# A change to a kernel

A Trainium2 kernel in raw Bass. Each change is traced through the code before it is run; then its result is given, and at the end why.

## The inputs

From the reference program:

~~~python
D_MODEL = 1024
BATCH = 1
SEQ = 512
DEPTH = 2
N_MIXERS = 2
NORM_EPS = 1e-6
MLA_HEADS = 8
MLA_Q_LORA = 384
MLA_KV_LORA = 256
MLA_NOPE = 128
MLA_ROPE = 64
MLA_V = 128
ROPE_THETA = 10000.0
ATTN_QBLOCK = 128
HG_HEADS = 8
HG_DK = D_MODEL // HG_HEADS
HG_DV = D_MODEL // HG_HEADS
HG_CHUNK = 64
PEER_HEADS = 8
PEER_NKEYS = 128
PEER_EXPERTS = PEER_NKEYS * PEER_NKEYS
PEER_QDIM = 256
PEER_HALF = PEER_QDIM // 2
PEER_TOPK = 16
PEER_TBLOCK = 128
kernel_name = 'hybrid_mla_hgrn2_peer'
_drawn_inputs = setup_inputs
def setup_inputs(seed: int = 0) -> dict:
    key = jax.random.key(seed)
    ks = jax.random.split(key, 20)
    n_a = (DEPTH + N_MIXERS - 1) // N_MIXERS
    n_b = DEPTH // N_MIXERS
    F = HG_HEADS * HG_DK
    E = HG_HEADS * HG_DV
    def nrm(k, shape, scale):
        return jax.random.normal(k, shape, jnp.float32) * scale
    def gain(k, shape):
        return 1.0 + 0.02 * jax.random.normal(k, shape, jnp.float32)
    return {
        'x': nrm(ks[0], (BATCH, SEQ, D_MODEL), 1.0),
        'positions': jnp.broadcast_to(jnp.arange(SEQ, dtype=jnp.int32), (BATCH, SEQ)),
        'ln_mix': gain(ks[1], (DEPTH, D_MODEL)),
        'ln_ffn': gain(ks[2], (DEPTH, D_MODEL)),
        'ln_final': gain(ks[3], (D_MODEL,)),
        'mla_w_in': nrm(ks[4], (n_a, D_MODEL, MLA_Q_LORA + MLA_KV_LORA + MLA_ROPE), D_MODEL ** -0.5),
        'mla_q_norm': gain(ks[5], (n_a, MLA_Q_LORA)),
        'mla_w_q_up': nrm(ks[6], (n_a, MLA_Q_LORA, MLA_HEADS * (MLA_NOPE + MLA_ROPE)), MLA_Q_LORA ** -0.5),
        'mla_kv_norm': gain(ks[7], (n_a, MLA_KV_LORA)),
        'mla_w_kv_up': nrm(ks[8], (n_a, MLA_KV_LORA, MLA_HEADS * (MLA_NOPE + MLA_V)), MLA_KV_LORA ** -0.5),
        'mla_w_out': nrm(ks[9], (n_a, MLA_HEADS * MLA_V, D_MODEL), (MLA_HEADS * MLA_V) ** -0.5),
        'hg_w_in': nrm(ks[10], (n_b, D_MODEL, 2 * F + 2 * E), D_MODEL ** -0.5),
        'hg_lb': nrm(ks[11], (DEPTH, F), 0.5),
        'hg_out_norm': gain(ks[12], (n_b, E)),
        'hg_w_out': nrm(ks[13], (n_b, E, D_MODEL), E ** -0.5),
        'peer_w_q': nrm(ks[14], (DEPTH, D_MODEL, PEER_HEADS * PEER_QDIM), D_MODEL ** -0.5),
        'peer_sub_keys': nrm(ks[15], (DEPTH, PEER_HEADS, 2, PEER_NKEYS, PEER_HALF), PEER_HALF ** -0.5),
        'peer_u': nrm(ks[16], (DEPTH, PEER_EXPERTS, D_MODEL), D_MODEL ** -0.5),
        'peer_v': nrm(ks[17], (DEPTH, PEER_EXPERTS, D_MODEL), (PEER_HEADS * PEER_TOPK) ** -0.5),
    }
def setup_inputs(seed=0):
    import zlib
    import numpy as np
    out = dict(_drawn_inputs(seed))
    spreads = {}
    factors = {'ln_mix': 3.158,
     'ln_ffn': 41.147,
     'ln_final': 9.027,
     'mla_q_norm': 8.0,
     'mla_kv_norm': 8.0,
     'hg_out_norm': 18.052}
    for name, (base, spread) in spreads.items():
        noise = np.random.default_rng([zlib.crc32(name.encode()), seed]).standard_normal(out[name].shape)
        drawn = base * np.exp(spread * noise) if base else spread * noise
        out[name] = __import__('jax').numpy.asarray(drawn.astype(out[name].dtype))
    for name, factor in factors.items():
        out[name] = (out[name] * factor).astype(out[name].dtype)
    return out
~~~

## The kernel

This version passes the check below. Parts that the changes do not touch are left out, as marked.

~~~python
from contextlib import ExitStack
import numpy as np
import concourse.bass as bass
from concourse import mybir
ALU = mybir.AluOpType
ACT = mybir.ActivationFunctionType
AX = mybir.AxisListType
F32 = mybir.dt.float32
F32R = mybir.dt.float32r
BF16 = mybir.dt.bfloat16
F16 = mybir.dt.float16
I32 = mybir.dt.int32
U32 = mybir.dt.uint32
P = 128
SEQ, DM = 512, 1024
TT = SEQ // P
KC = DM // P
HEADS = 8
EPS = 1e-6
Q_LORA, KV_LORA, NOPE, ROPE = 384, 256, 128, 64
QC, VC = Q_LORA // P, KV_LORA // P
Q_TILES = HEADS + HEADS * ROPE // P
PARTNER = [lane ^ 16 for lane in range(32)]
ATT_SCALE = float(NOPE + ROPE) ** -0.5
THETA = 10000.0
# ... lines 26 to 31 stand in the diff
SMALLEST_F = 2.0 ** -63
INV_2PI = 1.0 / (2.0 * np.pi)
ROUNDER = 12582912.0
TWO_PI = [6.28125, 0.0019350051879882812]
TWO_PI.append(2.0 * np.pi - TWO_PI[0] - TWO_PI[1])
PI_BELOW = 3.1415925
RING = 4
APART = 2
AFTER_VALUES = (TT - 1, *range(TT - 1))
GF = 4
GG = NKEYS // GF
DENSE_T = TT - 1
D = DENSE_T * P
FAR = TT - 1
QUADS = D // 4
HALF_QUADS = 8
HALF_TOK = 4 * HALF_QUADS
HALVES = QUADS // HALF_QUADS
ROWS = 6
EARLY_ROWS = 4
FIRST_GATHER = 12
FIRST_DVE_LOW = 36
ROUTES_AT = 38
FIRST_QUAD, END_QUAD = 41, 118
FAR_STEPS = NKEYS - 6
STREAM = [("z", 6), ("q_up", 5), ("k_up", 2), ("v_up", 2), ("mla_out", 8),
          ("pq0", 16), ("u0", NKEYS), ("v0", NKEYS),
          ("hg_q", 8), ("hg_f", 8), ("hg_i", 8), ("hg_g", 8), ("hg_out", 8),
          ("pq1", 16), ("u1", NKEYS), ("v1", NKEYS)]
BASE, N_TILES = {}, 0
for _name, _n in STREAM:
    BASE[_name] = N_TILES
    N_TILES += _n
C_ID, C_ONE, C_IOTA, C_CAUSAL, C_INV, C_SGN, C_COLS = 0, 128, 256, 384, 512, 513, 514
G_NAMES = [("mix0", KC), ("ffn0", KC), ("mix1", KC), ("ffn1", KC), ("q", QC), ("kv", VC), ("out", KC),
           ("lb0", KC), ("lb1", KC)]
G_AT, G_COLS = {}, 0
for _name, _n in G_NAMES:
    G_AT[_name] = G_COLS
    G_COLS += _n
ARENA = 26304
M_LEVEL, M_IOTA, M_PAIR, M_COLS = SEQ, SEQ + 8 * P, SEQ + 9 * P, SEQ + 9 * P + 2 * TOPK
GATE_UNIT = 4096.0
def quads_before(tile):
    return QUADS * min(max(tile - FIRST_QUAD, 0), END_QUAD - FIRST_QUAD) // (END_QUAD - FIRST_QUAD)
def dots_before(tile):
    first = FIRST_DVE_LOW - RING + 1
    return HK * min(max(tile - first, 0), NKEYS - first) // (NKEYS - first)
def dots_done_by(count):
    return next(t for t in range(NKEYS) if dots_before(t + 1) >= count)
def low_by_dve(n):
    return any(BASE[f"u{k}"] + FIRST_DVE_LOW <= n < BASE[f"v{k}"] + NKEYS for k in range(2))
def adds_before(step):
    return min(HK * step // FAR_STEPS, HK)
def lows_before(n):
    return sum(not low_by_dve(k) for k in range(n)), sum(low_by_dve(k) for k in range(n))
class Banks:
    def __init__(self):
        self.bank, self.before, self.ready, self.frees = {}, {}, {}, {}
        self.signals = 0
        self.count = {"act": 0, "dve": 0, "exp": 0, "state": 0, "kd": 0, "sum": 0, "spread": 0, "gate": 0}
        self.turn, self.last = {}, {}
    def add(self, key, frees, tile=None, banks=tuple(range(8))):
        n = self.turn.get(banks, 0)
        self.turn[banks] = n + 1
        bank = self.bank[key] = banks[n % len(banks)]
        self.before[key] = self.last.get(bank)
        self.last[bank] = key
        if tile is None:
            self.signals += 1
            self.ready[key] = ("ps_ready", self.signals)
        else:
            self.ready[key] = ("tile_used", tile + 1)
        self.count[frees] += 1
        self.frees[key] = (frees, self.count[frees])
SPREAD_AT = {(5, 6): 0, (6, 3): 1, (6, 6): 2, (7, 3): 3}
ROOTS = [(0, 4), (4, 7), (7, 8)]
def gate_parts(h, p):
    n = 8 * h + p
    return (2, 1, 2, 1, 1, 1, 0, 0)[(n - 4) % 8] if 4 <= n < 8 * HEADS - 4 else 0
def gate_finished(n):
    return n // 8 if n % 8 == 5 else None
def recurrence():
    part = 0
    while part < KC:
        yield "gate", 0, part
        part += 1
    for n in range(8 * HEADS + 2):
        h, p = divmod(n, 8)
        if n < 8 * HEADS:
            if p == 1:
                yield "kd", h, 0
            yield "a", h, p
            if p == 3:
                yield "st", h, 0
            if (h, p) in SPREAD_AT:
                yield "spread", SPREAD_AT[h, p], 0
            for k in range(gate_parts(h, p)):
                yield "gate", part // KC, part % KC
                part += 1
        if n >= 2 and (n - 2) % 8 == 7:
            yield "values", (n - 2) // 8, 0
            yield "ho", (n - 2) // 8, 0
        if n % 8 == 0 and n >= 16:
            yield "hss", n // 8 - 2, 0
    yield "spread", 4, 0
    yield "project", 0, 0
    yield "hss", HEADS - 1, 0
    yield "spread", 5, 0
    yield "spread", 6, 0
    yield "project", 2, 0
    yield "spread", 7, 0
def plan():
    b = Banks()
    def norm(k):
        for c in range(KC):
            b.add(("xT", k, c), "dve")
    def eight(name, last_tile, frees, banks=tuple(range(8))):
        for n in range(8):
            b.add((name, n), frees, last_tile if n == 7 else None, banks)
    norm(0)
    for m in range(6):
        b.add(("z", m), "dve" if m == 5 else "act", BASE["z"] + m)
        if m in (3, 5):
            b.add(("zss", m // 5), "sum")
    for m in range(Q_TILES):
        end = 3 * m + 2
        last = end % 8 == 7 or m == Q_TILES - 1
        b.add(("q_up", m), "act" if m < HEADS else "dve", BASE["q_up"] + end // 8 if last else None)
    for m in range(8):
        end = 2 * m + 1
        b.add(("k_up", m), "act", BASE["k_up"] + end // 8 if end % 8 == 7 else None)
    for n in range(8):
        b.add(("v_up", n), "act", BASE["v_up"] + VC - 1 if n == 7 else None, (3, 4, 5, 6, 7))
        if n == 1:
            for k in range(AHEAD):
                b.add(("s", k), "exp", None, (0, 1, 2, 3))
    for n in range(AHEAD, 4 * HEADS + AHEAD + 1):
        if n < 4 * HEADS:
            b.add(("s", n), "exp", None, (0, 1, 2, 3))
        if AHEAD <= n < 4 * HEADS + AHEAD:
            b.add(("pT", n - AHEAD), "act", None, (4, 5))
        if n > AHEAD and (n - AHEAD) % 4 == 0:
            b.add(("o", (n - AHEAD) // 4 - 1), "dve", None, (6, 7))
    eight("mla_out", BASE["mla_out"] + 7, "dve")
    def peer(layer):
        norm(2 * layer + 1)
        for n in range(17):
            if n < 16:
                b.add((f"pq{layer}", n), "act", BASE[f"pq{layer}"] + n)
            if n >= 1:
                b.add((f"sc{layer}", n - 1), "act")
        for n in range(2 * DENSE_T):
            b.add((f"v{layer}", n), "dve", BASE[f"v{layer}"] + NKEYS - 1 if n == 2 * DENSE_T - 1 else None,
                  (4, 5, 6, 7, 0, 1))
    peer(0)
    norm(2)
    for n in range(8):
        b.add(("hg_q", n), "act", BASE["hg_q"] + n)
    for n in range(8):
        b.add(("hg_f", n), "act", BASE["hg_f"] + n)
    eight("hg_i", BASE["hg_i"] + 7, "act", (2, 3, 6, 0, 1, 4, 5, 7))
    for what, h, p in recurrence():
        if what == "a":
            b.add(("a", h, p), "dve", None, (0, 1))
        elif what == "gate":
            if p == 0:
                b.add(("hg_g", h), "gate", BASE["hg_g"] + h, (6,))
        elif what not in ("values", "project"):
            b.add((what, h), *{"spread": ("spread", None, (4,)), "kd": ("kd", None, (4,)), "st": ("state", None, (5,)),
                               "ho": ("act", None, (7,)), "hss": ("sum", None, (5,))}[what])
    eight("hg_out", BASE["hg_out"] + 7, "dve", (0, 1, 2, 3, 6, 7, 5, 4))
    peer(1)
    return b
def model(nc, x, pos, consts, masks, gains, fgain, frows, mla_t, hg_t, pq_t, keys_t, u_t, u_rows, v_t, out):
    jobs = plan()
    ctx = ExitStack()
    with ctx:
        def sb(name, shape, dt=F32):
            return ctx.enter_context(nc.sbuf_tensor(name, shape, dt))
        sems = {}
        def sem(name):
            if name not in sems:
                sems[name] = ctx.enter_context(nc.semaphore(name))
            return sems[name]
        acts_dram = nc.dram_tensor("acts_dram", [NKEYS, P, D], F32, kind="Internal").ap()
        gates_dram = nc.dram_tensor("gates_dram", [GG, P, HALVES, GF, HALF_TOK], F32, kind="Internal").ap()
        PS = ctx.enter_context(nc.psum_tensor("PS", [P, 8, 512], F32))
        w_raw = sb("w_raw", [P, RING, 1024])
        w_hi = sb("w_hi", [P, RING, 1024], F32R)
        w_lo = sb("w_lo", [P, RING, 1024], F32R)
        x_hi = sb("x_hi", [P, KC, SEQ], F32R)
        x_lo = sb("x_lo", [P, KC, SEQ], F32R)
        resid = sb("resid", [P, TT, DM])
        const = sb("const", [P, C_COLS])
        mask_bits = sb("mask_bits", [P, M_COLS], mybir.dt.uint16)
        mask = mask_bits[:, :].bitcast(BF16)
        gain = sb("gain", [P, G_COLS])
        stat = sb("stat", [P, 16])
        arena = sb("arena", [P, ARENA])
        row_top, row_rec, row_bias, row_sum = (
            [stat[:, AHEAD * n + k:AHEAD * n + k + 1] for k in range(AHEAD)] for n in range(4))
        ident = const[:, C_ID:C_ID + P]
        ones = const[:, C_ONE:C_ONE + P]
        iota = const[:, C_IOTA:C_IOTA + P]
        causal = const[:, C_CAUSAL:C_CAUSAL + P]
        keep = mask[:, 0:SEQ]
        iota_pairs = mask[:, M_IOTA:M_PAIR].rearrange("p (e w) -> p e w", w=2)
        pair16 = mask[:, M_PAIR:M_COLS].rearrange("p (a w) -> p a w", w=2)
        level_mask = [mask[:, SEQ + P * n:SEQ + P * (n + 1)] for n in range(8)]
        def f32(ap):
            return ap.bitcast(F32)
        def cut(offset, *shape):
            n = int(np.prod(shape))
            ap = arena[:, offset:offset + n]
            if len(shape) == 1:
                return ap
            names = "abcd"[:len(shape)]
            return ap.rearrange(f"p ({' '.join(names)}) -> p {' '.join(names)}", **dict(zip(names, shape)))
        zT = cut(0, 5, SEQ)
        cosT, sinT = cut(3584, SEQ), cut(4096, SEQ)
        tmp = cut(4608, 4, SEQ)
        qn, kn = cut(6656, HEADS, SEQ), cut(10752, HEADS, SEQ)
        qr, kr = cut(14848, 4, SEQ), cut(16896, SEQ)
        vtok = cut(17408, TT, DM)
        pT = cut(21504, 2, TT, SEQ)
        prob = cut(0, AHEAD, SEQ)
        posi = tmp[:, 1, :].bitcast(I32)
        scaled = cut(22176, TT, DM)
        act_st = cut(0, RING, D)
# ... lines 262 to 321 left out
        def tile_order(k):
            return AFTER_VALUES if k in (2, 4) else tuple(range(TT))
# ... lines 324 to 332 left out
        def was_freed(eng, key):
            frees, count = jobs.frees[key]
            eng.wait_ge(freed[frees], count)
        def wait_low(eng, n):
            by_pool, by_dve = lows_before(n)
            if low_by_dve(n):
                eng.wait_ge(dve_low, by_dve + 1)
            else:
                eng.wait_ge(pool_low, by_pool + 1)
# ... lines 342 to 366 left out
        def _(sp):
# ... lines 368 to 371 left out
            def load_range(name, count, first=0):
                tiles = blocks[name]
                for k in range(first, first + count):
# ... lines 375 to 383 left out
            def experts(layer):
# ... lines 385 to 387 left out
                was_freed(sp, ("mla_out", 7) if layer == 0 else ("hg_out", 7))
# ... lines 389 to 440 left out
        def _(pool):
            def lows(first, end):
                for n in range(first, end):
# ... lines 444 to 446 left out
            def gather(layer, first, end):
                for k in range(first, end):
# ... lines 449 to 493 left out
        def _(act):
# ... lines 495 to 527 left out
            def norm(k, last_tile=None):
                rstd_of_resid(k)
                if k == 0:
                    for n in range(2):
                        high(n, n, 0)
                    act.wait_ge(sem("gain_in"), 16)
                else:
                    for n in range(last_tile - APART + 1, last_tile + 1):
                        next_high(n)
                for c in range(KC):
                    g = G_AT[["mix0", "ffn0", "mix1", "ffn1"][k]] + c
                    ready(act, ("xT", k, c))
                    act.activation(x_hi[:, c, :], PSb(("xT", k, c)), ACT.Copy,
                                   scale=gain[:, g:g + 1]).then_inc(sem("x_high"), 1)
# ... lines 542 to 544 left out
            norm(0)
# ... lines 546 to 626 left out
            for n in range(8 - APART):
                next_high(BASE["mla_out"] + n)
            def experts(layer):
# ... lines 630 to 633 left out
                norm(2 * layer + 1, bq - 1)
# ... lines 635 to 677 left out
                for s in range(2 * NKEYS):
# ... lines 679 to 685 left out
                    if s < 2 * NKEYS - APART:
# ... lines 687 to 697 left out
            norm(2, BASE["v0"] + NKEYS - 1)
# ... lines 699 to 723 left out
            def decay(h):
                act.wait_ge(sem("cumulated"), h + 1)
                if h >= 2:
                    was_freed(act, ("st", h - 2))
# ... lines 728 to 746 left out
            def roots(b):
                first, last = ROOTS[b]
                was_freed(act, ("hss", last - 1))
                act.activation(root_sq[:, first:last, :], mean_sq[:, first:last, :], ACT.Sqrt)\
# ... lines 751 to 765 left out
            was_freed(act, ("hg_i", 1))
# ... lines 767 to 805 left out
            for n in range(8 - APART):
# ... lines 807 to 810 left out
        def _(dve):
# ... lines 812 to 832 left out
            def norm(k, name=None, scale=scale_rows):
                for i in range(TT + 1):
                    if i == 1 and k in (2, 4):
                        scale(k, 0)
                    if i < TT and (i or k not in (2, 4)):
                        if name is not None:
                            add_to_resid(name, tile_order(k)[i])
                        if i >= 2 or i == 1 and k not in (2, 4):
                            scale(k, i - 1)
                        mean_square(k, i)
                    if i == TT:
                        scale(k, i - 1)
                if scale is not scale_rows:
                    return
                for c in range(KC):
                    g = G_AT[["mix0", "ffn0", "mix1", "ffn1"][k]] + c
                    dve.wait_ge(sem("x_high"), KC * k + c + 1)
                    free(dve.scalar_tensor_tensor(x_lo[:, c, :], PSb(("xT", k, c)), gain[:, g:g + 1],
                                                  f32(x_hi[:, c, :]), ALU.mult, ALU.subtract),
                         ("xT", k, c))
            def add_to_resid(name, t):
# ... lines 854 to 857 left out
                was_freed(dve, (name, 2 * t + 1))
                dve.sem_inc(sem("resid_done"), 1)
            dve.memset(stat[:, 12:13], 1.0).then_inc(sem("one_made"), 1)
            norm(0)
# ... lines 862 to 887 left out
            def latent_mean(n):
# ... lines 889 to 891 left out
                was_freed(dve, ("zss", n))
                dve.sem_inc(sem("latent_mean"), 1)
            def scale_latents(n, ms):
                dve.wait_ge(sem("latent_root"), n + 1)
                chain(dve.reciprocal(tmp[:, n, :], tmp[:, n, :]))
                for m in ms:
                    was_freed(dve, ("z", m))
# ... lines 899 to 916 left out
            was_freed(dve, ("q_up", Q_TILES - 1))
            dve.sem_inc(sem("rotated"), 1)
            def row_max(n):
# ... lines 920 to 922 left out
                if n >= AHEAD:
                    was_freed(dve, ("s", n - AHEAD))
# ... lines 925 to 937 left out
            for n in range(4 * HEADS):
                w = (n % 4 + 1) * P
                was_freed(dve, ("s", n))
# ... lines 941 to 1006 left out
            def experts(layer):
                bu, bv = BASE[f"u{layer}"], BASE[f"v{layer}"]
                norm(2 * layer + 1, "mla_out" if layer == 0 else "hg_out")
                dve.wait_ge(sem("far_gain_in"), 16 * (layer + 1))
                dve.tensor_tensor(far_x, scaled[:, FAR, :], far_gain, ALU.mult).then_inc(sem("far_scaled"), 1)
                for n in range(16):
                    was_freed(dve, (f"sc{layer}", n))
# ... lines 1014 to 1124 left out
            norm(2, "v0")
            out_gain = gain[:, G_AT["out"]:G_AT["out"] + HEADS]
            chain(dve.tensor_scalar(out_gain, out_gain, 0.5, None, ALU.mult))
            for h in range(HEADS):
                was_freed(dve, ("hg_f", h))
# ... lines 1130 to 1154 left out
            def mask_level(n):
# ... lines 1156 to 1164 left out
                was_freed(dve, ("a", h, p - 1))
# ... lines 1166 to 1183 left out
            def gate_head(h):
                was_freed(dve, ("ho", h))
                was_freed(dve, ("hg_g", h))
# ... lines 1187 to 1197 left out
            def head_rstd(b):
                first, last = ROOTS[b]
                dve.wait_ge(sem("head_root"), b + 1)
                dve.reciprocal(rstd[:, first:last, :], root_sq[:, first:last, :]).then_inc(sem("head_rstd"), 1)
            def gated(h):
# ... lines 1203 to 1205 left out
                was_freed(dve, ("spread", h))
# ... lines 1207 to 1211 left out
            for n in range(8 * HEADS):
                h, k = divmod(n, 8)
                scale_level(n)
                if n >= 2:
                    mask_level(n - 2)
                if k == 3 and h >= 2:
                    head_mean(h - 2)
                if gate_finished(n) is not None:
                    gate_silu(gate_finished(n))
                if k == 6:
                    dve.wait_ge(sem("decay"), h + 1)
                    states(h)
                if k == 7:
                    if h >= 1:
                        gate_head(h - 1)
                    dve.wait_ge(sem("level_x"), (h + 1) * LEVELS)
                    dve.tensor_tensor(gq[:, h, :], gq[:, h, :], e_all[:, h % 2, :], ALU.mult)\
                       .then_inc(sem("q_decayed"), 1)
                if (h, k) == (5, 5):
                    head_rstd(0)
                if (h, k) in ((6, 1), (6, 6), (7, 1), (7, 6)):
                    gated({(6, 1): 0, (6, 6): 1, (7, 1): 2, (7, 6): 3}[h, k])
                if (h, k) in ((7, 1), (7, 3), (7, 5)):
                    gated_low(k // 2)
            mask_level(8 * HEADS - 2)
            mask_level(8 * HEADS - 1)
            gated_low(3)
            head_mean(6)
            head_rstd(1)
            gated(4)
            gate_head(7)
            head_mean(7)
            gated(5)
            gated_low(4)
            head_rstd(2)
            gated(6)
            gated_low(5)
            gated(7)
            gated_low(6)
            gated_low(7)
            experts(1)
            dve.wait_ge(sem("product_made"), 2 * NKEYS)
            dve.sem_inc(sem("final_free"), 1)
            def scale_final(k, i):
                t = tile_order(k)[i]
                if i == 0:
                    dve.wait_ge(sem("fgain_in"), 16)
                reciprocal_root(k, i)
                dve.scalar_tensor_tensor(final[:, t, :], resid[:, t, :], stat[:, t:t + 1], final_gain,
                                         ALU.mult, ALU.mult).then_inc(sem("final_made"), 1)
            norm(4, "v1", scale_final)
        @block.tensor
        def _(pe):
            def begin(key):
                if jobs.before[key] is not None:
                    was_freed(pe, jobs.before[key])
            def end(mm, key):
                return mm.then_inc(sem(jobs.ready[key][0]), 1)
            def three(ps, wh, wl, xh, xl, start, stop):
                pe.matmul(ps, wh, xh, start=start, stop=False)
                pe.matmul(ps, wh, xl, start=False, stop=False)
                return pe.matmul(ps, wl, xh, start=False, stop=stop)
            def across(ps, slot, normed=None, first=0, last=KC):
                cols = ps.shape[-1]
                for kc in range(first, last):
                    if normed is not None:
                        was_freed(pe, ("xT", normed, kc))
                    w = slice(kc * P, (kc + 1) * P)
                    mm = three(ps, w_hi[:, slot, w], w_lo[:, slot, w], x_hi[:, kc, 0:cols], x_lo[:, kc, 0:cols],
                               kc == 0, kc == KC - 1)
                return mm
            def projection(name, m, normed=None):
                n = BASE[name] + m
                wait_low(pe, n)
                begin((name, m))
                end(across(PSb((name, m)), n % RING, normed if m == 0 else None), (name, m))
            def half_row(name, kcs, x_at, kc, n):
                slot, xc = (BASE[name] + kc) % RING, x_at + kc
                t, w = slice(n // 2 * P, n // 2 * P + P), slice(n % 2 * 512, n % 2 * 512 + 512)
                if kc == 0:
# ... lines 1292 to 1303 stand in the diff
                        if t == 0:
                            wait_low(pe, BASE[name] + kc)
                            x_wait(kc)
                        for n in (2 * t, 2 * t + 1):
                            mm = half_row(name, kcs, x_at, kc, n)
                            if kc == kcs - 1:
                                end(mm, (name, n))
                        if t == TT - 1 and kc < kcs - 1:
                            mm.then_inc(tile_used, 1)
            def norm(k):
                for i, t in enumerate(tile_order(k)):
                    pe.wait_ge(sem("scaled"), TT * k + i + 1)
                    for c in range(KC):
                        if i == 0:
                            begin(("xT", k, c))
                        mm = pe.transpose(PSb(("xT", k, c))[:, t * P:(t + 1) * P],
                                          scaled[:, t, c * P:(c + 1) * P], ident)
                        if i == TT - 1:
                            end(mm, ("xT", k, c))
            pe.wait_ge(sem("ident_in"), 16)
            norm(0)
            pe.wait_ge(sem("const_in"), 16)
            def sum_of_squares(n, ms):
                begin(("zss", n))
                for m in ms:
                    pe.wait_ge(sem("latent_sq"), m + 1)
                    mm = pe.matmul(PSb(("zss", n)), ones, qn[:, m, :], start=m == ms[0], stop=m == ms[-1])
                end(mm, ("zss", n))
            for k in range(4):
                projection("z", k, 0)
            sum_of_squares(0, range(QC))
            projection("z", 4)
            wait_low(pe, BASE["z"] + 5)
            begin(("z", 5))
            for kc in range(KC):
                mm = across(PSb(("z", 5)), (BASE["z"] + 5) % RING, None, kc, kc + 1)
                if kc < QC + VC:
                    mm.then_inc(sem("latent_room"), 1)
            end(mm, ("z", 5))
            sum_of_squares(1, range(QC, QC + VC))
            def blocks_of(name, count, kcs, x_at):
                for m in range(count):
                    begin((name, m))
                    for kc in range(kcs):
                        b = kcs * m + kc
                        n = BASE[name] + b // 8
                        w = slice(b % 8 * P, b % 8 * P + P)
                        if name == "q_up" and m == 0:
                            pe.wait_ge(sem("latent_low"), kc + 1)
                        if b % 8 == 0:
                            wait_low(pe, n)
                        mm = three(PSb((name, m)), w_hi[:, n % RING, w], w_lo[:, n % RING, w],
                                   x_hi[:, x_at + kc, :], x_lo[:, x_at + kc, :], kc == 0, kc == kcs - 1)
                        if b % 8 == 7 and kc < kcs - 1:
                            mm.then_inc(tile_used, 1)
                    end(mm, (name, m))
            blocks_of("q_up", Q_TILES, QC, 0)
            pe.wait_ge(sem("latent_low"), QC + VC)
            blocks_of("k_up", 8, VC, QC)
            def score(n):
                h, qt = n // 4, n % 4
                w, q, part = (qt + 1) * P, slice(qt * P, qt * P + P), slice(h % 2 * 64, h % 2 * 64 + 64)
                begin(("s", n))
                s = PSb(("s", n))[:, 0:w]
                pe.matmul(s, qn[:, h, q], kn[:, h, 0:w], start=True, stop=False)
                end(pe.matmul(s, qr[part, h // 2, q], kr[part, 0:w], start=False, stop=True), ("s", n))
            for t in range(TT):
                for kc in range(VC):
                    if t == 0:
                        wait_low(pe, BASE["v_up"] + kc)
                    for n in (2 * t, 2 * t + 1):
                        mm = half_row("v_up", VC, QC, kc, n)
                        if kc == VC - 1:
                            end(mm, ("v_up", n))
                    if t == TT - 1 and kc < VC - 1:
                        mm.then_inc(tile_used, 1)
                if t == 0:
                    pe.wait_ge(sem("rotated"), 1)
# ... lines 1382 to 1393 stand in the diff
                        mm = pe.transpose(PSb(("pT", k))[:, j * P:(j + 1) * P],
                                          prob[:, k % AHEAD, j * P:(j + 1) * P], ident)
                    end(mm, ("pT", k))
                if n > AHEAD and (n - AHEAD) % 4 == 0:
                    h = (n - AHEAD) // 4 - 1
# ... lines 1399 to 1410 stand in the diff
                    pe.sem_inc(gates_made, 4)
                norm(2 * layer + 1)
                for n in range(17):
                    if n < 16:
                        key = (f"pq{layer}", n)
                        wait_low(pe, bq + n)
                        begin(key)
                        end(across(PSb(key), (bq + n) % RING, 2 * layer + 1 if n == 0 else None), key)
                    if n >= 1:
                        key = (f"sc{layer}", n - 1)
                        begin(key)
                        if n == 1:
                            pe.wait_ge(sem("keys_in"), 16 * (layer + 1))
                        was_freed(pe, (f"pq{layer}", n - 1))
                        for t in range(TT):
                            mm = pe.matmul(PSb(key)[:, t * P:(t + 1) * P], qT[:, (n - 1) % 2, t * P:(t + 1) * P],
                                           keysT[:, n - 1, :], start=True, stop=True)
                        end(mm, key)
                was_freed(pe, (f"sc{layer}", 15))
                def route_rows():
                    for n in range(3):
                        pe.wait_ge(*((sem("routed"), layer + 1) if n < 2 else (sem("gates"), layer + 1)))
                        for t in range(DENSE_T):
                            src = ids[:, n, t, :] if n < 2 else top[:, t].rearrange("p h k -> p (h k)")
                            mm = pe.transpose(PS[:, 4 + n, t * P:(t + 1) * P], src, ident)
                        mm.then_inc(sem("routeT_ps"), 1)
                def spread(q):
                    pe.wait_ge(sem("routeT"), layer + 1)
                    pe.wait_ge(onehots, QUADS // 2 * layer + q // 2 + 1)
                    pe.wait_ge(gate_moved, QUADS * layer + q + 1)
                    o = q // 2 % 2
                    for k in range(4):
                        for w in range(2):
                            mm = pe.matmul(PS[:, 4 + q % 4, k * P:(k + 1) * P], onehot1[:, o, q % 2 * 4 + k],
                                           onehot2[:, o, w, q % 2 * 4 + k], start=w == 0, stop=w == 1)
                    mm.then_inc(gates_made, 1)
                for c in range(NKEYS):
                    if c == ROUTES_AT:
                        route_rows()
                    for q in range(quads_before(c), quads_before(c + 1)):
                        spread(q)
                    wait_low(pe, bu + c)
                    pe.wait_ge(gelu_done, NKEYS * layer + c + 1)
                    across(PS[:, c % 4, 0:D], (bu + c) % RING).then_inc(tile_used, 1)
                pe.wait_ge(gate_moved, QUADS * (layer + 1) + 4)
                def value_rows(c, n):
                    xh, xl = product_at(x_hi, c), product_at(x_lo, c)
                    key, w = (f"v{layer}", n), slice(n % 2 * 512, n % 2 * 512 + 512)
                    mm = three(PSb(key), xh[:, n // 2], xl[:, n // 2], w_hi[:, (bv + c) % RING, w],
                               w_lo[:, (bv + c) % RING, w], c == 0, c == NKEYS - 1)
                    return end(mm, key) if c == NKEYS - 1 else mm
                for c in range(NKEYS - APART):
                    wait_low(pe, bv + c)
                    pe.wait_ge(sem("product_low"), NKEYS * layer + c + 1)
                    for n in range(2 * DENSE_T):
                        if c == 0 and n == 4:
                            pe.wait_ge(gelu_done, NKEYS * (layer + 1) + 2)
                        mm = value_rows(c, n)
                    mm.then_inc(tile_used, 1)
                for t in range(DENSE_T):
                    for c in range(NKEYS - APART, NKEYS):
                        if t == 0:
                            wait_low(pe, bv + c)
                            pe.wait_ge(sem("product_low"), NKEYS * layer + c + 1)
                        for n in (2 * t, 2 * t + 1):
                            mm = value_rows(c, n)
                        if t == DENSE_T - 1 and c < NKEYS - 1:
                            mm.then_inc(tile_used, 1)
                pe.wait_ge(gelu_done, NKEYS * (layer + 1) + 4)
            experts(0)
            norm(2)
            for name in ("hg_q", "hg_f"):
                for m in range(8):
                    projection(name, m, 2 if name == "hg_q" else None)
            token_major("hg_i", 8, 0, lambda kc: None, APART)
            def upper(ap, p):
                return ap.rearrange("p (b s m) -> p b s m", s=2, m=P >> p)[:, :, 1]
            for what, h, p in recurrence():
                if what == "kd":
                    begin(("kd", h))
# ... lines 1491 to 1510 left out
                elif what == "st":
                    begin(("st", h))
                    if h == 0:
                        was_freed(pe, ("hg_i", 7))
                    was_freed(pe, ("kd", h))
# ... lines 1516 to 1545 left out
                elif what == "project":
                    for kc in (h, h + 1):
                        wait_low(pe, BASE["hg_out"] + kc)
                        pe.wait_ge(sem("gated_low"), kc + 1)
                        for n in range(4):
                            half_row("hg_out", 8, 0, kc, n)
                elif what == "values":
                    begin(("ho", h))
                    was_freed(pe, ("a", h, LEVELS))
# ... lines 1555 to 1559 left out
                else:
                    was_freed(pe, ("st", h))
# ... lines 1562 to 1567 left out
            for kc in range(4):
                for n in range(4, 8):
                    mm = half_row("hg_out", 8, 0, kc, n)
                mm.then_inc(tile_used, 1)
            token_major("hg_out", 8, 0, lambda kc: pe.wait_ge(sem("gated_low"), kc + 1), APART, 4)
# ... lines 1573 to 1646 left out
~~~

## The check

Each version is built for the chip and then run in the instruction-level simulator with its race detector on. The run must end, and the outputs must be finite and agree with the reference within bounds. A version can fail by a data race, a semaphore race, a deadlock, NaN or inf, wrong values, a read of memory that it has not written, or a refusal by the build. The simulator fills memory that was never written with NaN and refuses most reads of bytes that still belong to an earlier tile.

## Change 1, to the kernel above

~~~diff
--- before.py
+++ after.py
@@ -26,6 +26,7 @@
 NKEYS, TOPK = 128, 16
 HK = HEADS * TOPK
 AHEAD = 3
+OUT_EARLY = [(kc, n) for kc in range(3) for n in range(2)]
 LEVELS = 7
 STAIRS = 8 * TOPK + 8
 LOWEST = -3.0e38
@@ -1292,12 +1293,13 @@
                     begin((name, n))
                 return three(PSb((name, n)), x_hi[:, xc, t], x_lo[:, xc, t], w_hi[:, slot, w],
                              w_lo[:, slot, w], kc == 0, kc == kcs - 1)
-            def token_major(name, kcs, x_at, x_wait, apart=1, first=0):
+            def token_major(name, kcs, x_at, x_wait, apart=1, first=0, early=()):
                 for kc in range(first, kcs - apart):
                     wait_low(pe, BASE[name] + kc)
                     x_wait(kc)
                     for n in range(8):
-                        mm = half_row(name, kcs, x_at, kc, n)
+                        if (kc, n) not in early:
+                            mm = half_row(name, kcs, x_at, kc, n)
                     mm.then_inc(tile_used, 1)
                 for t in range(TT):
                     for kc in range(kcs - apart, kcs):
@@ -1382,12 +1384,20 @@
                     was_freed(pe, ("k_up", 7))
                     for n in range(AHEAD):
                         score(n)
+            def out_rows(kcs):
+                for kc in kcs:
+                    wait_low(pe, BASE["mla_out"] + kc)
+                    was_freed(pe, ("o", kc))
+                    for n in range(2):
+                        half_row("mla_out", 8, 0, kc, n)
             for n in range(AHEAD, 4 * HEADS + AHEAD + 1):
                 if n < 4 * HEADS:
                     score(n)
                 if AHEAD <= n < 4 * HEADS + AHEAD:
                     k = n - AHEAD
                     h, qt = k // 4, k % 4
+                    if k == 4 * HEADS - 1:
+                        out_rows(range(2))
                     pe.wait_ge(sem("prob"), k + 1)
                     begin(("pT", k))
                     for j in range(qt + 1):
@@ -1399,12 +1409,14 @@
                     begin(("o", h))
                     if h == 0:
                         was_freed(pe, ("v_up", 7))
+                    if h == HEADS - 1:
+                        out_rows(range(2, 3))
                     was_freed(pe, ("pT", 4 * h + 3))
                     for j in range(TT):
                         mm = pe.matmul(PSb(("o", h))[:, j * P:SEQ], vtok[:, j, h * P:(h + 1) * P],
                                        pT[:, h % 2, j, j * P:SEQ], start=j == 0, stop=j == TT - 1)
                     end(mm, ("o", h))
-            token_major("mla_out", 8, 0, lambda kc: was_freed(pe, ("o", kc)), APART)
+            token_major("mla_out", 8, 0, lambda kc: was_freed(pe, ("o", kc)), APART, 0, OUT_EARLY)
             def experts(layer):
                 bu, bv, bq = BASE[f"u{layer}"], BASE[f"v{layer}"], BASE[f"pq{layer}"]
                 if layer == 0:
~~~

### Trace

1. The diff, hunk by hunk.
- Constants: adds `OUT_EARLY`, the pairs (kc, n) for kc 0..2 and n 0..1.
- `token_major`: gains `early=()`, and skips `half_row` for the pairs in it. Touches the PSUM tiles ("mla_out", n), the `w_hi`/`w_lo` slots and `tile_used`.
- New `out_rows(kcs)`: waits for the weight tile and for ("o", kc), then issues `half_row` for n = 0 and 1. At `k == 4 * HEADS - 1` it runs `out_rows(range(2))` before the last pT transposes.
- At `h == HEADS - 1` it runs `out_rows(range(2, 3))` before the last value matmuls. The final `token_major("mla_out", ...)` call passes `0, OUT_EARLY`.
- `plan()` is not in the diff, so banks, predecessors and counts stay as they were.

2. Coverage of the sum. For mla_out, kcs = 8 and apart = 2, so the first loop of `token_major` has kc = 0..5. At kc = 0, 1, 2 it skips n = 0, 1 and issues n = 2..7; at kc = 3..5 it issues all eight; kc = 6, 7 come from the second loop. `out_rows` supplies (0,0), (0,1), (1,0), (1,1), then (2,0), (2,1). Each pair appears once. For n = 0 and 1 the kc = 0 matmul is issued first with `kc == 0` as its start, so the bits are cleared once per group. In the skipping iterations `mm` is the n = 7 matmul, so `mm.then_inc(tile_used, 1)` still has an instruction and fires once per tile. PE starts and completes matmuls in program order, as the Trainium skill's TensorE page states, so that increment also covers the early readers. Closed.

3. Signals. `end(mm, (name, n))` is called only at kc = 7, and `out_rows` calls no `end`, so the order of `ps_ready` and `tile_used` increments is the plan's order. No extra increment arises. The call's `hg_i` and `hg_out` siblings keep `early=()`, so they skip nothing. Closed.

4. Operands. The early rows read `x_hi[:, xc, t]` and `x_lo[:, xc, t]` with x_at = 0 and t = 0..127, as stationary, and `w_hi[:, slot, w]` with w = 0..511 or 512..1023, as moving. These are the operands that `token_major` uses for the same pairs. The data wait is `was_freed(pe, ("o", kc))`, the same as the lambda's. For kc = 0, 1 at k = 31, o 0 and o 1 were issued at n = 7 and n = 11, and n is now 34; for kc = 2 the head was issued at n = 15. All precede the wait. The DVE lines that free "o" are left out. Nothing in this step depends on a later PE instruction.

5. Weight tile waits. `BASE["mla_out"]` is 6 + 5 + 2 + 2 = 15, so tiles 15, 16 and 17 use slots 3, 0 and 1. `wait_low(pe, 15)` depends on the high half by Activation and the low half by the pool or Vector engine. The position of Activation's high halves relative to its freeing of pT 31 is in left-out lines, so whether these waits can be met at k = 31 is not settled here.

6. PSUM banks of the early rows. `half_row` does `if kc == 0: begin((name, n))`, and `begin` waits for `jobs.before[key]`. Which bank do ("mla_out", 0) and ("mla_out", 1) have? `add` keeps a turn counter per bank tuple. Uses of the default tuple 0..7 before mla_out:
- norm(0): 8, turn 8.
- z: 6 plus two zss, turn 16.
- q_up: `Q_TILES = HEADS + HEADS * ROPE // P` = 8 + 4 = 12, turn 28.
- k_up: 8, turn 36.
- v_up uses (3, 4, 5, 6, 7), s uses (0, 1, 2, 3), pT uses (4, 5), o uses (6, 7); none of them moves the default counter.
So ("mla_out", 0) takes `banks[36 % 8]` = 4 and ("mla_out", 1) takes 37 % 8 = 5. Both are banks of the pT transposes.

7. Their predecessors. pT k takes bank 4 for even k and bank 5 for odd k. The last in bank 4 is pT 30 and the last in bank 5 is pT 31. At `b.add(("mla_out", 0), ...)`, `self.last[4]` is ("pT", 30); at ("mla_out", 1), `self.last[5]` is ("pT", 31). The plan records all 32 pT tiles before `eight("mla_out", ...)`, so `before` follows plan order, wherever PE now issues the rows.

8. The counts. "act" frees before the pT tiles: z 0..4 give 5, q_up 0..7 give 8, k_up 8, v_up 8, in all 29. pT k has count 30 + k, so pT 30 needs 60 and pT 31 needs 61. The next "act" frees after 61 belong to pq0.

9. PE's stream at a middle trip, then the last. At n = 18, k = 15: the new condition is false, PE waits `prob` >= 16, begins pT 15 and transposes four blocks; unchanged. At n = 34, k = 31, h = 7, qt = 3: the condition `k == 4 * HEADS - 1` is true, so `out_rows(range(2))` comes before `pe.wait_ge(sem("prob"), k + 1)`, before `begin(("pT", k))` and before the transposes of pT 31.
- kc = 0, n = 0: `begin(("mla_out", 0))` waits for act >= 60. pT 30 was transposed and ended at n = 33, so Activation can reach 60. The three matmuls go to bank 4.
- kc = 0, n = 1: `begin(("mla_out", 1))` waits for act >= 61, the freeing of pT 31.

10. Can 61 be reached at that point? Count 61 is the evacuation of pT 31 out of PSUM, which needs `ps_ready` from `end(mm, ("pT", 31))`. That matmul stands below in the same PE stream, behind the blocked wait. Could another "act" free substitute for it? The only later ones are pq0 and beyond, whose matmuls are still later on PE. The individual freeing lines on Activation are left out, but the planned total up to pT 30 is 60, so the 61st would need an unplanned increment. PE waits for Activation to drain a tile that PE has not produced, and Activation waits for PE: a closed cycle.

11. The remaining place. `out_rows(range(2, 3))` at h = 7 has kc = 2, so it calls no `begin`, and waits only for tile 17 and ("o", 2). It would be reached at n = 35, after the blocked point, so it does not matter.

12. Weighing. Coverage, starts, signals and operands of the moved rows close. The fault is the second early row at kc = 0: its bank 5 is handed over by pT 31, yet it is issued before pT 31. That holds on every schedule, since it follows from PE's own program order, and no unordered access is met earlier because `begin` blocks first. The uncertain weight waits of step 5 could only block still earlier, with the same kind of result. The forecast is a hang in the attention tail, with PE stuck at `begin(("mla_out", 1))`.

Verdict before the run: it deadlocks (chance of passing: 3 in 100).

### Result

The version deadlocked.

~~~text
DeadlockException: Deadlock detected!
simulate(): machine quiescent with 32 timeline(s) still parked — deadlock:
  core 0 I-103: parked on SemWait { wait: SyncWait { sync_type: semaphore, id: 111, ant_name: Some("pool_low"), wait_mode: sem_ge_imm, wait_value: Some(20), wait_reg: None }, receive_overhead_ns: 0 }
  core 0 I-10736: parked on SemWait { wait: SyncWait { sync_type: semaphore, id: 179, ant_name: Some("o_high"), wait_mode: sem_ge_imm, wait_value: Some(8), wait_reg: None }, receive_overhead_ns: 7 }
  core 0 I-18102: parked on SemWait { wait: SyncWait { sync_type: semaphore, id: 102, ant_name: Some("act_freed"), wait_mode: sem_ge_imm, wait_value: Some(61), wait_reg: None }, receive_overhead_ns: 29 }
[cut]
~~~

## Trying a fix

Step 10 found it: "act_freed" at "wait_value: Some(61)" on I-18102 is the freeing of pT 31, awaited by `begin(("mla_out", 1))`, while pT 31 stands below it on PE. A repair that keeps the early rows ahead of pT 31 must give mla_out 0 and 1 banks whose last tile precedes pT 31; banks 1 and 0, left by s 29 and s 28, do.

~~~diff
--- before.py
+++ after.py
@@ -175,5 +175,5 @@
         if n > AHEAD and (n - AHEAD) % 4 == 0:
             b.add(("o", (n - AHEAD) // 4 - 1), "dve", None, (6, 7))
-    eight("mla_out", BASE["mla_out"] + 7, "dve")
+    eight("mla_out", BASE["mla_out"] + 7, "dve", (1, 0, 2, 3, 4, 5, 6, 7))
     def peer(layer):
         norm(2 * layer + 1)
~~~

The two begins now wait for exp counts 30 and 29, which PE's wait for `prob` >= 31 at k = 30 likely already covers. The default turn counter loses eight turns, so modulo 8 every later bank stays; only the predecessors of norm(1) change, all mla_out tiles that the Vector engine frees without needing those transposes. The left-out evacuation must not assume ascending bank pairs; hg_out's pair (5, 4) suggests it does not. Tile 17's readiness before o 7 is the remaining risk. Chance of passing: 86 in 100.

The patched version passed the check.

The run confirms that with banks 1 and 0 the early rows no longer wait on pT 31, that the tile 17 wait is met and that no second fault shows; the patched version was not run on a chip. The patch cures the fault and keeps every hoisted row. It also changes a hand-over: xT 0 to 3 of norm(1) now follow mla_out 4 to 7 instead of 0 to 3. What the forecast says of the Vector engine's evacuation rests partly on left-out lines.

## Why change 1 failed

The deciding rule comes from the code: an in-order stream cannot wait on its own later instruction. Before the change, PE issued every pT transpose ahead of the first mla_out row, so the plan's bank hand-over agreed with PE's order. The Trainium skill's hang page lists unsatisfiable waits as a cause, so a chip would hang too; that was not run.

The trace in hindsight. Steps 7 to 10 decided it, and they hold. Step 5 left the weight waits open, and step 4 left the lines that free "o" unseen. The parked wait, if PE's, shows that PE had passed the tile 15 wait, the ("o", 0) wait and the first early row's `begin`. Step 10 rested on the plan's total, because Activation's individual freeing lines are left out; the result supports it. The waits of kc = 1 and 2 lay behind the block in the failing run; the patched version, which keeps them in place, ran to its end, so they can be met there.

To carry over. When matmuls are hoisted in PE's stream while a plan still assigns banks in the old order, recompute each hoisted tile's bank and predecessor, and check that the predecessor's freeing needs nothing that PE issues after the new `begin`.
